# A change to a kernel

A Trainium2 kernel in raw Bass. Each change is traced through the code before it is run; then its result is given, and at the end why.

## The inputs

From the reference program:

~~~python
D_MODEL = 1024
BATCH = 1
SEQ = 1024
DEPTH = 2
DEC_BATCH = 1
DEC_SEQ = 32
PAST_LEN = 512
CHUNK = 64
QBLOCK = 128
N_A = DEPTH // 2
N_B = DEPTH - N_A
H_A = 8
DK_A = D_MODEL // (2 * H_A)
DV_A = D_MODEL // H_A
QK_A = H_A * DK_A
V_A = H_A * DV_A
IN_A = 2 * QK_A + 2 * V_A + 2 * H_A
H_B = 8
HD_B = D_MODEL // (2 * H_B)
K_B = H_B * 2 * HD_B
V_B = H_B * 2 * HD_B
Q_B = H_B * 2 * HD_B
D_FF = 4 * D_MODEL
EPS = 1e-6
NEG_INF = -1e30
kernel_name = 'yoco_mlstm_diffattn_stream_step'
_drawn_inputs = setup_inputs
def setup_inputs(seed: int = 0) -> dict:
    key = jax.random.key(seed)
    ks = jax.random.split(key, 32)
    def nrm(k, shape, scale):
        return jax.random.normal(k, shape, jnp.float32) * scale
    return {
        'x_prompt': nrm(ks[0], (BATCH, SEQ, D_MODEL), 1.0),
        'x_sample': nrm(ks[1], (DEC_BATCH, DEC_SEQ, D_MODEL), 1.0),
        'cache_k': nrm(ks[2], (DEC_BATCH, PAST_LEN, H_B, 2, HD_B), 1.0),
        'cache_v': nrm(ks[3], (DEC_BATCH, PAST_LEN, H_B, 2 * HD_B), 1.0),
        'state_c': nrm(ks[4], (N_A, DEC_BATCH, H_A, DK_A, DV_A), 0.5),
        'state_n': nrm(ks[5], (N_A, DEC_BATCH, H_A, DK_A), 0.5),
        'state_m': nrm(ks[6], (N_A, DEC_BATCH, H_A), 1.0),
        'w_in_a': nrm(ks[7], (N_A, D_MODEL, IN_A), D_MODEL ** -0.5),
        'b_i_a': nrm(ks[8], (N_A, H_A), 0.1),
        'b_f_a': 3.0 + nrm(ks[9], (N_A, H_A), 0.5),
        'g_h_a': 1.0 + nrm(ks[10], (N_A, V_A), 0.02),
        'w_out_a': nrm(ks[11], (N_A, V_A, D_MODEL), V_A ** -0.5),
        'g_kv': 1.0 + nrm(ks[12], (D_MODEL,), 0.02),
        'w_kv': nrm(ks[13], (D_MODEL, K_B + V_B), D_MODEL ** -0.5),
        'w_q_b': nrm(ks[14], (N_B, D_MODEL, Q_B), D_MODEL ** -0.5),
        'lambda_q1': nrm(ks[15], (N_B, HD_B), 0.1),
        'lambda_k1': nrm(ks[16], (N_B, HD_B), 0.1),
        'lambda_q2': nrm(ks[17], (N_B, HD_B), 0.1),
        'lambda_k2': nrm(ks[18], (N_B, HD_B), 0.1),
        'g_sub_b': 1.0 + nrm(ks[19], (N_B, V_B), 0.02),
        'w_o_b': nrm(ks[20], (N_B, V_B, D_MODEL), V_B ** -0.5),
        'g_mix_pre': 1.0 + nrm(ks[21], (DEPTH, D_MODEL), 0.02),
        'g_mix_post': 1.0 + nrm(ks[22], (DEPTH, D_MODEL), 0.02),
        'g_ffn_pre': 1.0 + nrm(ks[23], (DEPTH, D_MODEL), 0.02),
        'g_ffn_post': 1.0 + nrm(ks[24], (DEPTH, D_MODEL), 0.02),
        'w_up': nrm(ks[25], (DEPTH, D_MODEL, D_FF), D_MODEL ** -0.5),
        'w_down': nrm(ks[26], (DEPTH, D_FF, D_MODEL), D_FF ** -0.5),
    }
def setup_inputs(seed=0):
    import zlib
    import numpy as np
    out = dict(_drawn_inputs(seed))
    spreads = {}
    factors = {'g_h_a': 3.607,
     'g_kv': 2.857,
     'lambda_k2': 3.9,
     'g_sub_b': 5.544,
     'g_mix_post': 2.903,
     'g_ffn_pre': 3.21,
     'g_ffn_post': 3.373}
    for name, (base, spread) in spreads.items():
        noise = np.random.default_rng([zlib.crc32(name.encode()), seed]).standard_normal(out[name].shape)
        drawn = base * np.exp(spread * noise) if base else spread * noise
        out[name] = __import__('jax').numpy.asarray(drawn.astype(out[name].dtype))
    for name, factor in factors.items():
        out[name] = (out[name] * factor).astype(out[name].dtype)
    return out
~~~

## The kernel

This version passes the check below. Parts that the changes do not touch are left out, as marked.

~~~python
from contextlib import ExitStack
import math
import concourse.bass as bass
from concourse import mybir
F32 = mybir.dt.float32
F32R = mybir.dt.float32r
ALU = mybir.AluOpType
ACT = mybir.ActivationFunctionType
AX = mybir.AxisListType.X
P = 128
D = 1024
KB = D // P
SEQ, DEC = 1024, 32
T = SEQ + DEC
NG = 3
G = T // NG
# ... lines 17 to 21 left out
NCH = NT + 1
NPAIR = H // 2
DFF = 4 * D
FFG = DFF // 512
# ... lines 26 to 42 left out
G_KV = G_MLP0 + 36 * FFG
G_Q = G_KV + NG * N_KV
# ... lines 45 to 50 left out
def stream_step(nc, x_prompt, x_sample, cache_k, cache_v, state_c, state_n, state_m, w_in, b_i, b_f, g_h, w_out,
# ... lines 52 to 54 left out
    with ExitStack() as ctx:
# ... lines 56 to 68 left out
        RB = sb("RB", [P, T])
# ... lines 70 to 101 left out
        with ExitStack() as sc:
# ... lines 103 to 110 left out
            MT = sb("MT", [P, 2, G], F32, sc)
            M2 = sb("M2", [P, 2, G], F32, sc)
# ... lines 113 to 137 left out
        PS = ctx.enter_context(nc.psum_tensor("PS", [P, 8, 512], F32))
        def gcol(name, k):
            j = GAINS.index(name) * KB
            return GN[:, j + k:j + k + 1] if isinstance(k, int) else GN[:, bass.ds(k + j, 1)]
        def grp(g):
            return slice(g * G, (g + 1) * G)
        def spare(e, mlp):
            if mlp:
                c = slice(2 * G, 2 * G + 256)
                return XH[:, 4 * e:4 * e + 4, c], XL[:, 4 * e:4 * e + 4, c]
            c = slice(e * G, e * G + 256)
# ... lines 149 to 151 left out
        def kv_stage(n):
            return STG[:, n % 4, :] if n % 4 < 2 else STG2[:, n % 4 - 2, :]
# ... lines 154 to 217 left out
                return AS[self.f, self.slot, c:c + w]
            def total(self, m):
                return SM[self.f, self.hp, m, self.i:self.i + 1]
            def first_map(self):
                return P0[self.f, self.third, 0:self.keys]
            def second_map(self):
                return P1[self.f, self.par, 0:self.keys]
        FILL = (2, 3, 4, 5, 6, 7)
        TAKE = (4, 6, 8)
        OUT_ROUND = (6, 7, 8)
        ATT_SET = 8
        PH = {n: i + 1 for i, n in enumerate(PHASES)}
# ... lines 230 to 239 stand in the diff
            def __init__(self, name):
                self.b, self.mlp = BOUNDS[name], name in MLP_BOUND
                if self.mlp:
                    self.order = [(o, g) for g in range(NG) for o in range(KB)]
                else:
                    self.order = [(o, g) for o in range(4) for g in range(NG)]
                    self.order += [(o, g) for g in range(NG) for o in range(4, KB)]
                self.first = 0 if self.mlp else 12
                self.per = 8 if self.mlp else 4
            def adds(self, i):
                return 21 * self.b + sum(o > 0 for o, g in self.order[:i + 1])
            def whole(self, g):
                return self.adds(self.order.index((KB - 1, g)))
            def reuse(self, i):
                o, g = self.order[i]
# ... lines 255 to 260 stand in the diff
                return range(self.steps(23)[-1] + 1, 24)
            def at(self, n):
                return self.first + (n if self.mlp else n // 2)
        @block.sync
        def _(sp):
            gains_in, consts = sem("gains_in"), sem("consts")
            for j, (w, r) in enumerate([(g_mix_pre, 0), (g_mix_post, 16), (g_ffn_pre, 32), (g_ffn_post, 48)]):
                sp.dma_start(gain_rows[r:r + 16, :], w.rearrange("l (k p) -> (l k) p", p=P)).then_inc(gains_in, 16)
            sp.dma_start(gain_rows[64:72, :], g_kv.rearrange("(k p) -> k p", p=P)).then_inc(gains_in, 16)
            sp.dma_start(gain_rows[72:80, :], g_h.rearrange("l (k p) -> (l k) p", p=P)).then_inc(gains_in, 16)
            sp.dma_start(gain_rows[80:88, :], g_sub.rearrange("l (k p) -> (l k) p", p=P)).then_inc(gains_in, 16)
            x_t = x_prompt[0].rearrange("(t p) n -> t p n", p=P)
            for j in range(4):
# ... lines 274 to 322 left out
            order = [Chunk(n // 2, n % 2) for n in range(NCH)]
            for n in range(NT):
                unit_weights(19 + n)
                chunk_loads(order[n], order[n + 1], order[n + 2] if n + 2 < NCH else None)
# ... lines 327 to 343 left out
        def _(pe):
            mm_done, bank_free, w_lo = sem("mm_done"), sem("bank_free"), sem("w_lo")
# ... lines 346 to 349 left out
            def unit(s, w_count, g0, behind=None):
                pe.wait_ge(w_lo, w_count)
                for g in range(NG):
                    bank = PS[:, 3 * s + g, 0:G]
                    pe.wait_ge(bank_free, g0 + (g + 1))
                    for k in range(KB):
                        ws = slice(k * P, k * P + P)
                        mm = three(bank, WH[:, s, ws], WL[:, s, ws], XH[:, k, grp(g)], XL[:, k, grp(g)],
                                   k == 0, k == KB - 1)
                    mm.then_inc(mm_done, 1)
# ... lines 360 to 365 left out
            def first_pair(u0, g0, split, n=2, behind=None):
                pe.wait_ge(w_lo, u0 + n)
                pe.wait_ge(bank_free, g0 + 3 * n)
                for k in range(KB):
                    pe.wait_ge(sem("x_lo"), KB * SPLITS[split] + k + 1)
                    ws = slice(k * P, k * P + P)
                    for s in range(n):
                        for g in range(NG):
                            mm = three(PS[:, 3 * s + g, 0:G], WH[:, s, ws], WL[:, s, ws], XH[:, k, grp(g)],
                                       XL[:, k, grp(g)], k == 0, k == KB - 1)
                            if k == KB - 1:
                                mm.then_inc(mm_done, 1)
                    if behind is not None:
                        behind(k)
            def sums(name, what, total, count):
                pe.wait_ge(sem(total), count)
                for c, t0, L in pieces(int(what[1])):
                    mm = pe.matmul(PS[0:L, 7, c:c + 1], SQ[:, t0:t0 + L], ones[:, :], start=True, stop=True)
                mm.then_inc(sem("tok_sum"), 1)
            def spread(name, what):
                n = stat(name, what)
                pe.wait_ge(sem("tok_pow"), n + 1)
                pe.wait_ge(sem("rb"), 3 + n)
                for p, (c, t0, L) in enumerate(pieces(int(what[1]))):
                    mm = pe.matmul(PS[:, 6, p * P:p * P + L], TV[0:L, 2, c:c + 1].to_broadcast([L, P]), ident[0:L, 0:L],
                                   start=True, stop=True)
                mm.then_inc(sem("tok_spread"), 1)
            def y_sums(name, g):
                it = Items(name)
                sums(name, f"y{g}", "yq_add", it.whole(g))
            def x_sums(name, g):
                sums(name, f"x{g}", "xq_add", 21 * BOUNDS[name] + 7 * g + 7)
            def along(name, half_item):
                for n, g in ((20, 0), (36, 1)):
                    if half_item == n:
# ... lines 401 to 407 stand in the diff
                        spread(name, "x0")
            def spread_first():
                pe.wait_ge(sem("n0_pow"), 1)
                for t in range(NCH):
                    L = P if t < NT else DEC
                    if t == NT:
                        pe.wait_ge(sem("rb"), 1)
                    mm = pe.matmul(PS[:, 6 + t // 4 % 2, (t % 4) * P:(t % 4) * P + L],
                                   TV[0:L, 2, t:t + 1].to_broadcast([L, P]), ident[0:L, 0:L], start=True, stop=True)
                    if t % 4 == 3 or t == NT:
                        mm.then_inc(sem("n0_spread"), 1)
            barrier(pe, PH["load"])
            pe.wait_ge(sem("gains_in"), 16 * 7)
# ... lines 421 to 438 left out
            for g in range(NG):
                pe.wait_ge(sem("x_lo0"), -(-(g + 1) * G // P))
                for k in range(KB):
                    mm = three(PS[0:40, 5 - g, 0:G], WGH[:, k, :], WGL[:, k, :], XH[:, k, grp(g)], XL[:, k, grp(g)],
# ... lines 443 to 506 left out
            def fill(C, g):
                s = (C.par + 1) % 2
                pe.wait_ge(w_lo, C.n + (FILL0 + 1))
                pe.wait_ge(bank_free, 3 * C.n + (RING + 3 * FILL0 + g))
                for k in range(KB):
                    ws = slice(k * P, k * P + P)
                    mm = three(PS[:, 7, 0:G], WH[:, s, ws], WL[:, s, ws], XH[:, k, grp(g)], XL[:, k, grp(g)],
                               k == 0, k == KB - 1)
                mm.then_inc(mm_done, 1)
# ... lines 516 to 528 left out
            pe.wait_ge(bank_free, RING + 3 * FILL0)
# ... lines 530 to 540 left out
            def out_last(name, u0, g0):
                for u in (2, 3):
                    unit(u % 2, u0 + u + 1, g0 + 3 * u)
                for g in range(NG):
                    for u in range(4, KB):
# ... lines 546 to 548 left out
                        pe.wait_ge(bank_free, g0 + 12 + t + 1)
                        for k in range(KB):
# ... lines 551 to 554 left out
                            mm = three(PS[:, t % 6, 0:G], wh, wl, XH[:, k, grp(g)], XL[:, k, grp(g)], k == 0, k == KB - 1)
                            if k == 3:
                                along(name, 4 * t + 2)
                        mm.then_inc(mm_done, 1)
                        along(name, 4 * t + 4)
            first_pair(U_OUT, G_OUT, "h")
            out_last("b0", U_OUT, G_OUT)
            def boundary(name, u0, g0):
                b, nu = BOUNDS[name], UNITS_AT[name]
                for g in range(NG):
                    for s in range(nu):
                        if g == 0:
                            pe.wait_ge(w_lo, u0 + s + 1)
                        pe.wait_ge(bank_free, g0 + nu * g + s + 1)
                        for k in range(KB):
                            if s == 0:
                                pe.wait_ge(sem("bx_lo"), 24 * b + 8 * g + k + 1)
                            ws = slice(k * P, k * P + P)
                            wh, wl = (WH[:, s, ws], WL[:, s, ws]) if s < 2 else spare_block(s - 2 if name == "b1" else s, k)
                            mm = three(PS[:, (nu * g + s) % 6, 0:G], wh, wl, XH[:, k, grp(g)], XL[:, k, grp(g)],
                                       k == 0, k == KB - 1)
                            if (g, s, k) == (0, 0, 5):
# ... lines 577 to 585 stand in the diff
                    if g == 0:
                        x_sums(name, 2)
                    if g == 1:
                        spread(name, "x2")
                if name == "b1":
                    unit(0, u0 + 5, g0 + 12, last_stat)
                else:
                    unit(1, u0 + 4, g0 + 9, last_stat)
            def mlp(l, u0, g0):
                def group(j, first=False):
                    for m in range(4 if first else 0, 4):
                        unit(m % 2, 8 * j + (u0 + m + 1), 36 * j + (g0 + 3 * m))
                    for d in range(4):
                        s = d % 2
                        pe.wait_ge(w_lo, 8 * j + (u0 + 5 + d))
                        for b in range(2):
                            for g in range(NG):
                                pe.wait_ge(bank_free, 36 * j + (g0 + 12 + 6 * d + 3 * b + g + 1))
                                for k in range(4):
# ... lines 605 to 608 left out
                                    mm = three(PS[:, 3 * b + g, 0:G], WH[:, s, ws], WL[:, s, ws],
                                               HH[:, k, grp(g)], HL[:, k, grp(g)], k == 0, k == 3)
                                mm.then_inc(mm_done, 1)
# ... lines 612 to 614 left out
                j, name = FFG - 1, ("b1", "b3")[l]
                for m in range(4):
                    unit(m % 2, 8 * j + (u0 + m + 1), 36 * j + (g0 + 3 * m))
                for g in range(NG):
                    for d in range(4):
                        for b in range(2):
# ... lines 621 to 623 left out
                            pe.wait_ge(bank_free, 36 * j + (g0 + 12 + i + 1))
                            for k in range(4):
# ... lines 626 to 632 left out
                                mm = three(PS[:, i % 6, 0:G], wh, wl, HH[:, k, grp(g)], HL[:, k, grp(g)], k == 0, k == 3)
                            mm.then_inc(mm_done, 1)
                            along(name, 2 * i + 2)
            boundary("b0", U_MLP0, G_MLP0)
            mlp(0, U_MLP0, G_MLP0)
            boundary("b1", U_KV, G_KV)
            def row_op(q):
                v, r = q // 3, q % 3
                pe.wait_ge(bank_free, RING + G_KV + (9 + v if v < 4 else 3 * v + 3))
                pe.wait_ge(sem("kv_rows"), max(q - 1, 0))
                if r == 2:
                    mm = pe.transpose(PS[0:DEC, 6 + q % 2, 0:P], kv_stage(v)[:, SEQ:T], ident[:, :])
                else:
                    for t in range(4):
                        c = (4 * r + t) * P
                        mm = pe.transpose(PS[:, 6 + q % 2, t * P:t * P + P], kv_stage(v)[:, c:c + P], ident[:, :])
# ... lines 649 to 654 left out
            for n in range(5, N_KV - 1):
                unit(n % 2, U_KV + n + 1, G_KV + 3 * n, rows_behind(n))
            n = N_KV - 1
            pe.wait_ge(w_lo, U_KV + n + 1)
            pe.wait_ge(bank_free, G_KV + 3 * n + 3)
            for k in range(KB):
                ws = slice(k * P, k * P + P)
                for g in range(NG):
                    mm = three(PS[:, 3 + g, 0:G], WH[:, 1, ws], WL[:, 1, ws], XH[:, k, grp(g)], XL[:, k, grp(g)],
                               k == 0, k == KB - 1)
                    if k == KB - 1:
                        mm.then_inc(mm_done, 1)
# ... lines 667 to 675 left out
            def att_scores(t, first):
# ... lines 677 to 679 left out
                if t.i == 0:
                    pe.wait_ge(bank_free, 3 * t.h + (RING + G_Q + 3))
# ... lines 682 to 732 left out
            def att_fill(q, t):
                s = (t.hp + 1) % 2
                i0 = 12 * FILL.index(t.i)
# ... lines 736 to 740 left out
                if i0 % 24 == 0:
                    pe.wait_ge(bank_free, 6 * q + (RING + unit0 + g))
                for k in range((i0 % 24) // 3, (i0 % 24) // 3 + 4):
                    ws = slice(k * P, k * P + P)
                    mm = three(PS[:, 7, 0:G], WH[:, s, ws], WL[:, s, ws], XH[:, k, grp(g)], XL[:, k, grp(g)],
                               k == 0, k == KB - 1)
                if i0 % 24 == 12:
                    mm.then_inc(mm_done, 1)
            def att_cache(q, t):
                pe.wait_ge(sem("ck_in"), 32 * q + (16 * t.hp + 16))
                pe.wait_ge(bank_free, 6 * q + (RING + G_Q + 3 * (t.hp + 1)))
# ... lines 752 to 754 left out
            def att_turn_of_loop(q, first=False, last=False):
                for m in range(TPT + (3 if last else 0)):
# ... lines 757 to 761 left out
                    if m < TPT and t.i in OUT_ROUND and not (first and t.hp == 0):
                        att_out(t.h - 1, 1 - t.hp, OUT_ROUND.index(t.i), t.n - 3)
# ... lines 764 to 767 left out
                    if not (first and m < 3):
                        o = Tile(q, m - 3)
                        if m < TPT and t.i in OUT_ROUND and not (first and t.hp == 0):
                            pe.wait_ge(sem("a_otc"), 3 * t.h + (OUT_ROUND.index(t.i) - 2))
# ... lines 772 to 781 left out
            out_last("b2", U_WO, G_WO)
            boundary("b2", U_MLP1, G_MLP1)
            mlp(1, U_MLP1, G_MLP1)
            def out_rows(t):
                L = P if t < NT else DEC
                pe.wait_ge(sem("x_new"), 72 + 8 * (-(-(t * P + L) // G)))
                if t < 3:
                    pe.wait_ge(bank_free, RING + G_MLP1 + 36 * FFG)
# ... lines 790 to 799 left out
            y_sums("b3", 2)
            out_rows(2)
            spread("b3", "y2")
# ... lines 803 to 805 left out
        def _(act):
            mm_done, bank_free, w_hi = sem("mm_done"), sem("bank_free"), sem("w_hi")
            def split_hi(s, u2, g):
                act.wait_ge(sem(f"w_in{s}"), 16 * u2 + 16)
                if g is not None:
                    act.wait_ge(mm_done, g)
                act.activation(WH[:, s, :], WR[:, s, :], ACT.Copy).then_inc(w_hi, 1)
            def split_spare(e, u2, g, mlp):
                act.wait_ge(sem(f"w_in{e % 2}"), 16 * u2 + 16)
                act.wait_ge(mm_done, g)
                act.activation(spare(e, mlp)[0], raw_in(e % 2), ACT.Copy).then_inc(w_hi, 1)
            def take_first():
                for b, c in enumerate((slice(0, 512), slice(512, SEQ), slice(SEQ, T))):
                    act.wait_ge(sem("n0_spread"), b + 1)
                    act.activation(RB[:, c], PS[:, 6 + b % 2, 0:c.stop - c.start], ACT.Copy).then_inc(sem("rb"), 1)
            def take_rms(name, what):
                act.wait_ge(sem("tok_spread"), stat(name, what) + 1)
                act.activation(RB[:, grp(int(what[1]))], PS[:, 6, 0:G], ACT.Copy).then_inc(sem("rb"), 1)
            def square(it, i, freed):
                o, g = it.order[i]
                ps = PS[:, i % 6, 0:G]
                if it.mlp:
                    act.wait_ge(bank_free, freed + i + 1)
                else:
                    act.wait_ge(mm_done, freed - RING + i + 1)
                if it.reuse(i) is not None:
                    act.wait_ge(sem("yq_add"), it.reuse(i))
                act.activation(SQ[:, grp(g)] if o == 0 else STG[:, o % 2, grp(g)], Y[:, o, grp(g)] if it.mlp else ps,
                               ACT.Square).then_inc(sem("squared"), 1)
                if not it.mlp:
                    act.activation(Y[:, o, grp(g)], ps, ACT.Copy).then_inc(bank_free, 1)
            def x_step(name, j, pre):
                b, g, k = BOUNDS[name], j // KB, j % KB
                act.wait_ge(sem("x_new"), 24 * b + j + 1)
                act.activation(XH[:, k, grp(g)], X[:, k, grp(g)], ACT.Copy, scale=gcol(pre, k)).then_inc(sem("bx_hi"), 1)
                if k >= 3:
                    act.wait_ge(sem("xq_add"), 21 * b + 7 * g + k - 2)
                act.activation(SQ[:, grp(g)] if k == 0 else STG[:, k % 2, grp(g)], X[:, k, grp(g)], ACT.Square)\
                    .then_inc(sem("squared_x"), 1)
            def last_pass(name, pre, freed, u0, done):
                it = Items(name)
# ... lines 847 to 853 stand in the diff
                    if pre and i == it.at(18):
                        split_hi(0, u0 // 2, done[0])
# ... lines 856 to 870 stand in the diff
            act.activation(GN[:, :], PS[:, 7, 0:88], ACT.Copy).then_inc(sem("gains"), 1)
            def weights_hi():
                split_hi(0, 0, None)
                act.wait_ge(sem("wg_in"), 16)
                act.wait_ge(sem("wg_zero"), 2)
                act.activation(WGH[:, :, 0:8], WG[:, :, 0:8], ACT.Copy).then_inc(sem("wg_hi"), 1)
                act.activation(WGH[:, :, 32:40], WG[:, :, 8:16], ACT.Copy).then_inc(sem("wg_hi"), 1)
            def tile(t):
                return (slice(t * P, t * P + P), P) if t < NT else (slice(SEQ, T), DEC)
            def x_tile(t):
                c, L = tile(t)
                act.wait_ge(sem(f"x_in{t % 4}"), 16 * (t // 4) + 16)
                if t:
# ... lines 884 to 903 left out
            def stored_unit(i, s, n3, dst):
                act.wait_ge(bank_free, n3 + (RING + 3))
# ... lines 906 to 1027 left out
            def out_dense(name, g0, u0, pre, u1, g1):
# ... lines 1029 to 1037 left out
                last_pass(name, pre, RING + g0, u1, (g0 + 21, g0 + 22))
            act.wait_ge(sem("st_out"), 128)
            act.wait_ge(sem("m_st"), 32)
            out_dense("b0", G_OUT, U_OUT, "ffn_pre0", U_MLP0, G_MLP0)
            def mlp(l, u0, g0):
                def half(j, n, m, g):
                    act.wait_ge(bank_free, RING + 36 * j + (g0 + n + 1))
                    act.activation(HH[:, m, grp(g)], MT[:, n % 2, :], ACT.Square).then_inc(sem("h_hi"), 1)
                def up(j, first=False):
                    if first:
                        for n in range(9):
                            if n == 6:
                                split_hi(1, u0 // 2 + 1, g0 + 8)
                                take_rms(("b0", "b2")[l], "x2")
# ... lines 1052 to 1069 left out
                last_pass(("b1", "b3")[l], ("kv", None)[l], RING + g1, (U_KV, None)[l], (g1 + 18, g1 + 20))
            mlp(0, U_MLP0, G_MLP0)
# ... lines 1072 to 1090 left out
            def keys_out(n):
                act.wait_ge(bank_free, RING + G_KV + (9 + n if n < 4 else 3 * n + 3))
                store(n % 4, kT_s[n], kv_stage(n), "kt_st")
            def queries_in(k):
                act.wait_ge(sem("kv_last"), k + 1) if k < KB - 1 else act.wait_ge(mm_done, G_KV + 3 * N_KV)
# ... lines 1096 to 1107 left out
            split_hi(0, U_KV // 2 + 2, G_KV + 9)
            split_hi(1, U_KV // 2 + 2, G_KV + 10)
            take_rms("b1", "x2")
            for n in range(4):
                keys_out(n)
            for n in range(4, N_KV - 1):
# ... lines 1114 to 1117 left out
                split_hi(n % 2, (U_KV + n) // 2 + 1, G_KV + 3 * n + 3)
# ... lines 1119 to 1132 left out
            split_hi(1, (U_KV + N_KV) // 2, G_KV + 3 * N_KV)
# ... lines 1134 to 1192 left out
            def att_turn_of_loop(q, first=False, last=False):
                for m in range(TPT + (2 if last else 0)):
# ... lines 1195 to 1198 left out
                    if out:
                        if t.i == OUT_ROUND[0]:
                            act.wait_ge(sem("o_st"), 16 * (t.h - 1))
                        att_out(t.h - 1, OUT_ROUND.index(t.i), OTS)
# ... lines 1203 to 1221 left out
            out_dense("b2", G_WO, U_WO, "ffn_pre1", U_MLP1, G_MLP1)
            mlp(1, U_MLP1, G_MLP1)
# ... lines 1224 to 1230 left out
            take_rms("b3", "y2")
# ... lines 1232 to 1234 left out
        def _(dve):
            mm_done, bank_free, w_hi, w_lo = sem("mm_done"), sem("bank_free"), sem("w_hi"), sem("w_lo")
# ... lines 1237 to 1239 left out
            def split_spare(e, u1, mlp):
                dve.wait_ge(w_hi, u1)
                hi, lo = spare(e, mlp)
                dve.tensor_tensor(lo, raw_in(e % 2), hi.bitcast(F32), ALU.subtract).then_inc(w_lo, 1)
            def token_var(name, what):
                n, g = stat(name, what), int(what[1])
                dve.wait_ge(sem("tok_sum"), n + 1)
                dve.tensor_scalar(TV[:, 1, 3 * g:3 * g + 2], PS[:, 7, 3 * g:3 * g + 2], EPS, None, ALU.add)
                dve.tensor_scalar(TV[0:G - 2 * P, 1, 3 * g + 2:3 * g + 3], PS[0:G - 2 * P, 7, 3 * g + 2:3 * g + 3], EPS, None,
                                  ALU.add).then_inc(sem("tok_var"), 1)
            def rms_ready(name, what):
                dve.wait_ge(sem("rb"), 3 + stat(name, what) + 1)
            def step_lo(name, j, pre):
                g, k = j // KB, j % KB
                dve.wait_ge(sem("bx_hi"), 24 * BOUNDS[name] + j + 1)
                dve.scalar_tensor_tensor(XL[:, k, grp(g)], X[:, k, grp(g)], gcol(pre, k), XH[:, k, grp(g)].bitcast(F32),
                                         ALU.mult, ALU.subtract).then_inc(sem("bx_lo"), 1)
            def x_step(name, j, post, pre):
                g, k, n = j // KB, j % KB, 24 * BOUNDS[name] + j + 1
                if k == 0:
                    rms_ready(name, f"y{g}")
                for b in range(0 if k == 0 else k + 1, min(k + 2, KB)):
                    dve.tensor_tensor(Y[:, b, grp(g)], Y[:, b, grp(g)], RB[:, grp(g)], ALU.mult).then_inc(sem("y_scaled"), 1)
                dve.wait_ge(sem("y_scaled"), n)
                dve.scalar_tensor_tensor(X[:, k, grp(g)], Y[:, k, grp(g)], gcol(post, k), X[:, k, grp(g)], ALU.mult, ALU.add)\
                    .then_inc(sem("x_new"), 1)
                if pre and j:
                    step_lo(name, j - 1, pre)
            def add_square(it, i):
                o, g = it.order[i]
                if o:
                    dve.wait_ge(sem("squared"), 24 * it.b + i + 1)
                    dve.wait_ge(sem("yq_add"), it.adds(i) - 1)
                    dve.tensor_tensor(SQ[:, grp(g)], SQ[:, grp(g)], STG[:, o % 2, grp(g)], ALU.add)\
                        .then_inc(sem("yq_add"), 1)
            def add_x(it, j):
                g, k = j // KB, j % KB
                if k:
                    dve.wait_ge(sem("squared_x"), 24 * it.b + j + 1)
                    dve.wait_ge(sem("xq_add"), 21 * it.b + 7 * g + k - 1)
                    dve.tensor_tensor(SQ[:, grp(g)], SQ[:, grp(g)], STG[:, k % 2, grp(g)], ALU.add)\
                        .then_inc(sem("xq_add"), 1)
            def last_pass(name, post, pre, done, u0):
                it = Items(name)
                if not it.mlp:
                    add_square(it, it.first - 1)
                for i in range(it.first, 24):
                    o, g = it.order[i]
                    if it.mlp:
                        dve.wait_ge(mm_done, done + i + 1)
                        y = Y[:, o, grp(g)]
                        dve.tensor_tensor(y, y, PS[:, i % 6, 0:G], ALU.add).then_inc(bank_free, 1)
# ... lines 1292 to 1298 stand in the diff
                        if pre and j:
                            add_x(it, j - 1)
                    if pre and i == it.at(19 if it.mlp else 20):
                        split_lo(0, u0 + 1)
                    if pre and i == it.at(21):
# ... lines 1304 to 1320 stand in the diff
            def x_lo(k, gain, name):
                dve.wait_ge(sem("x_hi"), KB * SPLITS[name] + k + 1)
                if gain is None:
                    dve.tensor_tensor(XL[:, k, :], Y[:, k, :], XH[:, k, :].bitcast(F32), ALU.subtract)\
                        .then_inc(sem("x_lo"), 1)
                    return
                src = X[:, k, :] if name != "wo" else STG[:, k % 2, :] if k < KB - 2 else OTS if k < KB - 1 else OTL
                dve.scalar_tensor_tensor(XL[:, k, :], src, gcol(gain, k), XH[:, k, :].bitcast(F32),
                                         ALU.mult, ALU.subtract).then_inc(sem("x_lo"), 1)
            dve.memset(TV[:, :, :], 1.0)
            dve.memset(half[:, :], -0.5)
            dve.memset(mean_eps[:, 0:1], 1.0 / P)
            dve.memset(mean_eps[:, 1:2], EPS)
            dve.memset(ones[:, :], 1.0 / D)
            dve.sem_inc(bank_free, RING)
# ... lines 1336 to 1338 left out
            dve.tensor_scalar(GN[:, 80:88], GN[:, 80:88], 1.0 - LAM_INIT, None, ALU.mult)
# ... lines 1340 to 1346 left out
            def x_tile(t):
# ... lines 1348 to 1353 left out
                g0 = GAINS.index("mix_pre0") * KB
                dve.tensor_tensor(XG[:, t % 2, :, 0:L], X[:, :, c], GN[:, g0:g0 + KB].unsqueeze(2).to_broadcast([P, KB, L]),
                                  ALU.mult).then_inc(sem("x_scaled"), 1)
# ... lines 1357 to 1369 left out
            dve.tensor_scalar(TV[:, 1, :], TV[:, 0, :], 1.0 / D, EPS, ALU.mult, ALU.add).then_inc(sem("n0_var"), 1)
# ... lines 1371 to 1376 left out
            ln(dve.tensor_tensor(lam_in[:, 0, :], lam_in[:, 0, :], lam_in[:, 1, :], ALU.mult))
            ln(dve.tensor_tensor(lam_in[:, 2, :], lam_in[:, 2, :], lam_in[:, 3, :], ALU.mult))
# ... lines 1379 to 1382 left out
            for g in range(NG):
                dve.wait_ge(sem("gates_mm"), g + 1)
                dve.tensor_tensor(rows[0:H, R_LI, grp(g)], PS[0:H, 5 - g, 0:G], RB[0:H, grp(g)], ALU.mult)\
                    .then_inc(sem("gates_read"), 1)
                dve.tensor_tensor(rows[0:H, R_LF, grp(g)], PS[32:40, 5 - g, 0:G], RB[0:H, grp(g)], ALU.mult)\
                    .then_inc(sem("gates_read"), 1)
            def take(s, g, n):
                dve.wait_ge(mm_done, n)
                dve.tensor_tensor(STG[:, s, grp(g)], PS[:, 3 * s + g, 0:G], RB[:, grp(g)], ALU.mult)\
                    .then_inc(bank_free, 1)
# ... lines 1393 to 1409 left out
            gl(dve.tensor_scalar(gg, lf, -1.0, None, ALU.mult))
# ... lines 1411 to 1417 left out
            gl(dve.tensor_tensor_scan(fc, RST[:, :], lf, 0.0, ALU.mult, ALU.add))
# ... lines 1419 to 1446 left out
            def inter(C):
# ... lines 1448 to 1451 left out
                dve.tensor_tensor(QI[:, :, C.f], CH[:, C.par, 0:4, C.f], QI[:, :, C.f], ALU.mult).then_inc(sem("c_qi"), 1)
# ... lines 1453 to 1458 left out
            def weighted(C):
                dve.wait_ge(sem("c_scores"), C.n + 1)
                dve.wait_ge(sem("c_dt"), 8 * C.n + 8)
                for a in range(2):
                    dve.scalar_tensor_tensor(SD[C.f, a:H:2, C.f], PS[C.f, 3 + a, 0:4 * C.L].rearrange("p (h t) -> p h t", h=4),
                                             K_SCALE, DT[C.f, a:H:2, C.f], ALU.mult, ALU.mult).then_inc(sem("c_sd"), 1)
                dve.wait_ge(sem("c_kn"), C.n + 1)
                k3 = KN[C.f, :].rearrange("p (h d) -> p h d", h=H)
                dve.tensor_tensor(k3, k3, DT[C.f, :, C.L - 1:C.L].to_broadcast([C.L, H, DK]), ALU.mult)\
# ... lines 1468 to 1471 left out
            def denominator(C):
                dve.wait_ge(sem("c_qn"), 4 * C.n + 8)
                cl(C, 1, dve.scalar_tensor_tensor(C.number(4), C.number(2), -1.0, C.number(2), ALU.mult, ALU.max))
                cl(C, 2, dve.tensor_tensor(C.number(4), C.number(4), C.number(1), ALU.max))
                cl(C, 3, dve.reciprocal(C.number(3), C.number(4)))
            def update(C):
                S = C.state
                dve.wait_ge(sem("c_kv"), C.n + 1)
                for p in range(NPAIR):
                    new = PS[:, 3 + p // 3, (p % 3) * (DV + 1):(p % 3 + 1) * (DV + 1)]
                    dve.scalar_tensor_tensor(S[:, p, :], S[:, p, :], DEC4[:, p:p + 1], new, ALU.mult, ALU.add)\
                        .then_inc(sem("c_upd"), 1)
            def variance(C):
                dve.wait_ge(sem("c_sn"), C.n + 1)
                cl(C, 4, dve.reduce_sum(C.number(4), SN[C.f, :, :], AX))
                cl(C, 5, dve.tensor_tensor(C.number(5), C.number(3), C.number(3), ALU.mult))
                cl(C, 6, dve.tensor_tensor(C.number(5), C.number(5), C.number(4), ALU.mult))
                cl(C, 7, dve.tensor_scalar(C.number(5), C.number(5), 1.0 / DV, EPS, ALU.mult, ALU.add))
            def normed(C):
                dve.wait_ge(sem("c_pow"), C.n + 1)
                cl(C, 8, dve.tensor_tensor(C.number(7), C.number(6), C.number(3), ALU.mult))
                dve.tensor_tensor(HN[C.f, :, :], HN[C.f, :, :], C.number(7).unsqueeze(2).to_broadcast([C.L, H, DV]),
                                  ALU.mult).then_inc(sem("c_hs"), 1)
# ... lines 1495 to 1498 left out
            def take_o(C, g):
# ... lines 1500 to 1502 left out
                dve.wait_ge(mm_done, 3 * C.n + (3 * FILL0 + g + 1))
                dve.tensor_tensor(STG[:, s, grp(g)], PS[:, 7, 0:G], RB[:, grp(g)], ALU.mult).then_inc(bank_free, 1)
# ... lines 1505 to 1537 left out
            for k in range(KB):
# ... lines 1539 to 1541 left out
                dve.scalar_tensor_tensor(Y[:, k, :], Y[:, k, :], gcol("h", k), OG[:, k % 4, :], ALU.mult, ALU.mult)\
# ... lines 1543 to 1546 left out
            def out_dense(name, u0, g0, post, pre, u1):
# ... lines 1548 to 1557 left out
                last_pass(name, post, pre, g0, u1)
            out_dense("b0", U_OUT, G_OUT, "mix_post0", "ffn_pre0", U_MLP0)
            def mlp(l, u0, g0):
                def spot(n, first):
                    return (n % 3, n // 3, n % 6) if first and n < 9 else (n // 3, n % 3, n % 6)
                def low(j, n, first=False):
# ... lines 1564 to 1566 left out
                    dve.tensor_tensor(HL[:, m, grp(g)], M2[:, n % 2, :], HH[:, m, grp(g)].bitcast(F32), ALU.subtract)\
                        .then_inc(sem("h_lo"), 1)
                def up(j, first=False):
                    name = ("b0", "b2")[l]
                    for n in range(12):
# ... lines 1572 to 1574 left out
                        if first and n == 6:
                            split_lo(1, u0 + 4)
                            token_var(name, "x2")
                        if first and n < 9 and m == 0:
                            rms_ready(name, f"x{g}")
                        dve.wait_ge(mm_done, 36 * j + (g0 + n + 1))
                        dve.scalar_tensor_tensor(MT[:, n % 2, :], PS[:, bank, 0:G], 0.0, RB[:, grp(g)], ALU.max, ALU.mult)\
                            .then_inc(bank_free, 1)
# ... lines 1583 to 1585 left out
                def group(j, first=False):
                    up(j, first)
                    for d in range(4):
                        split_lo((d + 1) % 2, 8 * j + (u0 + d + 6))
                        for b in range(2):
                            for g in range(NG):
                                n = 12 + 6 * d + 3 * b + g
                                dve.wait_ge(mm_done, 36 * j + (g0 + n + 1))
                                y = Y[:, 2 * d + b, grp(g)]
                                if first:
                                    dve.tensor_copy(y, PS[:, 3 * b + g, 0:G]).then_inc(bank_free, 1)
                                else:
                                    dve.tensor_tensor(y, y, PS[:, 3 * b + g, 0:G], ALU.add).then_inc(bank_free, 1)
                group(0, first=True)
                with dve.Fori(1, FFG - 1) as j:
                    group(j)
                j = FFG - 1
                up(j)
                split_lo(1, 8 * j + (u0 + 6))
                for e in range(2):
                    split_spare(e, 8 * j + (u0 + 7 + e), True)
                last_pass(("b1", "b3")[l], ("ffn_post0", "ffn_post1")[l], ("kv", None)[l], 36 * j + g0 + 12, (U_KV, None)[l])
            mlp(0, U_MLP0, G_MLP0)
            for n in range(12):
                s, g = n % 4, n // 4
                if n == 8:
                    split_lo(0, U_KV + 5)
                    split_lo(1, U_KV + 6)
                    token_var("b1", "x2")
                if s == 0:
                    rms_ready("b1", f"x{g}")
                dve.wait_ge(mm_done, G_KV + n + 1)
                dve.tensor_tensor(kv_stage(s)[:, grp(g)], PS[:, n % 6, 0:G], RB[:, grp(g)], ALU.mult).then_inc(bank_free, 1)
            def kv_unit(n, ahead=True):
                dve.wait_ge(sem("kv_turned"), 3 * (n - 3))
                if n < H + 4:
                    dve.wait_ge(sem(f"kt_st{n % 4}"), 16 * (n // 4))
                for g in range(NG):
                    if g == 2 and ahead:
                        split_lo(n % 2, U_KV + n + 3)
                    dve.wait_ge(mm_done, G_KV + 3 * n + g + 1)
                    dve.tensor_tensor(kv_stage(n)[:, grp(g)], PS[:, 3 * (n % 2) + g, 0:G], RB[:, grp(g)], ALU.mult)\
                        .then_inc(bank_free, 1)
            for n in range(4, N_KV - 1):
                kv_unit(n)
            for k in range(KB):
                x_lo(k, "mix_pre1", "n2")
            kv_unit(N_KV - 1, False)
            split_lo(1, U_KV + N_KV + 2)
# ... lines 1635 to 1637 left out
            def take_q(g, n, s, bank):
                dve.wait_ge(mm_done, n)
                dve.scalar_tensor_tensor(QQ[:, s, grp(g)], PS[:, bank, 0:G], ATT_SCALE, RB[:, grp(g)],
                                         ALU.mult, ALU.mult).then_inc(bank_free, 1)
# ... lines 1642 to 1656 left out
            def att_share(t):
# ... lines 1658 to 1660 left out
                dve.scalar_tensor_tensor(t.number(3), t.total(0), t.number(2), lam[t.f, 5:6], ALU.mult, ALU.mult)\
                    .then_inc(sem("a_c"), 1)
            def att_combine(t):
                dve.wait_ge(sem("a_c"), t.n + 1)
                dve.scalar_tensor_tensor(t.first_map(), t.second_map(), t.number(3), t.first_map(), ALU.mult, ALU.add)\
                    .then_inc(sem("a_comb"), 1)
            def att_variance(h, hp):
                s0 = SM[:, hp, 0, :]
                dve.scalar_tensor_tensor(HS[:, 1, :], s0, EPS, s0, ALU.mult, ALU.mult)
# ... lines 1670 to 1672 left out
                dve.scalar_tensor_tensor(HS[:, 2, :], HS[:, 0, :], 1.0 / P, HS[:, 1, :], ALU.mult, ALU.add)\
                    .then_inc(sem("a_var"), 1)
            def att_norm(h, hp):
                dve.wait_ge(sem("a_pow"), h + 1)
                dve.tensor_tensor(OC[:, hp, :, :], OC[:, hp, :, :], HS[:, 3, :].unsqueeze(2).to_broadcast([P, NCH, P]),
                                  ALU.mult).then_inc(sem("a_on"), 1)
# ... lines 1679 to 1681 left out
            def att_turn_of_loop(q, first=False, last=False):
                for m in range(TPT + (4 if last else 0)):
# ... lines 1684 to 1686 left out
                    if m < TPT:
                        if t.i in TAKE and not (last and t.hp == 1):
                            g = TAKE.index(t.i)
# ... lines 1690 to 1708 left out
            out_dense("b2", U_WO, G_WO, "mix_post1", "ffn_pre1", U_MLP1)
            mlp(1, U_MLP1, G_MLP1)
# ... lines 1711 to 1714 left out
        def _(pool):
            def token_pow(name, what):
                n, g = stat(name, what), int(what[1])
# ... lines 1718 to 1729 left out
            barrier(pool, PH["load"])
            pool.wait_ge(sem("n0_var"), 1)
            pool.tensor_tensor(TV[:, 2, :], TV[:, 1, :], half[:, :], ALU.pow).then_inc(sem("n0_pow"), 1)
            pool.wait_ge(sem("gates_read"), 6)
            pool.memset(mask[:, :], 0.0).then_inc(sem("sel"), 1)
            pool.wait_ge(sem("sel"), 1)
            pool.affine_select(out=mask[:, :], in_=mask[:, :], compare_op=ALU.is_ge, fill=NEG, base=0,
                               pattern=[[1, LC]], channel_multiplier=-1).then_inc(sem("sel"), 1)
            def chunk_pow(C):
                pool.wait_ge(sem("c_den"), 8 * C.n + 7)
                pool.tensor_tensor(C.number(6), C.number(5), half[C.f, 0:H], ALU.pow).then_inc(sem("c_pow"), 1)
            with pool.Fori(0, NT // 2) as i:
                for m in range(2):
# ... lines 1743 to 1749 stand in the diff
                def group(j, first=False):
                    for n in range(12):
                        if first and n == 6:
                            token_pow(("b0", "b2")[l], "x2")
                        pool.wait_ge(sem("bank_free"), RING + 36 * j + (g0 + n + 1))
                        pool.tensor_tensor(M2[:, n % 2, :], MT[:, n % 2, :], MT[:, n % 2, :], ALU.mult)\
                            .then_inc(sem("h_sq"), 1)
                group(0, True)
                with pool.Fori(1, FFG) as j:
                    group(j)
            boundary("b0")
            mlp(0, G_MLP0)
            boundary("b1")
# ... lines 1763 to 1785 left out
            boundary("b2")
            mlp(1, G_MLP1)
            boundary("b3", False)
# ... lines 1789 to 1812 left out
~~~

## The check

Each version is built for the chip and then run in the instruction-level simulator with its race detector on. The run must end, and the outputs must be finite and agree with the reference within bounds. A version can fail by a data race, a semaphore race, a deadlock, NaN or inf, wrong values, a read of memory that it has not written, or a refusal by the build. The simulator fills memory that was never written with NaN and refuses most reads of bytes that still belong to an earlier tile.

## Change 1, to the kernel above

~~~diff
--- before.py
+++ after.py
@@ -230,10 +230,12 @@
         SPLITS = {n: i for i, n in enumerate(["h", "n2", "wo"])}
         BOUNDS = {n: i for i, n in enumerate(["b0", "b1", "b2", "b3"])}
         MLP_BOUND = ("b1", "b3")
+        STATS = {"b0": ("y0", "y1", "x0", "y2", "x1", "x2"), "b1": ("y0", "y1", "y2", "x0", "x1", "x2"),
+                 "b3": ("y0", "y1", "y2")}
+        STATS["b2"] = STATS["b0"]
         UNITS_AT = {"b0": 3, "b1": 4, "b2": 3}
         def stat(name, what):
-            order = ("y0", "y1", "x0", "y2", "x1", "x2") if name != "b3" else ("y0", "y1", "y2")
-            return 6 * BOUNDS[name] + order.index(what)
+            return 6 * BOUNDS[name] + STATS[name].index(what)
         def pieces(g):
             return [(3 * g + p, g * G + p * P, min(P, G - p * P)) for p in range(3)]
         class Items:
@@ -255,6 +257,8 @@
                 return self.adds(self.order.index((o - 2, g))) if o > 2 else None
             def steps(self, i):
                 i -= self.first
+                if self.b == BOUNDS["b1"]:
+                    return [(i - 11) // 2] if i >= 11 and i % 2 else []
                 js = [i - 11] if self.mlp else [2 * i - 10, 2 * i - 9]
                 return [j for j in js if j >= 0]
             def rest(self):
@@ -401,7 +405,7 @@
                         y_sums(name, g)
                     if half_item == n + 2:
                         spread(name, f"y{g}")
-                if name != "b3":
+                if name in ("b0", "b2"):
                     if half_item == 44:
                         x_sums(name, 0)
                     if half_item == 46:
@@ -577,9 +581,14 @@
                                 y_sums(name, 2)
                             if (g, s, k) == (0, 1, 1):
                                 spread(name, "y2")
-                            if (g, s, k) == (1, 0, 5):
+                            if name == "b1":
+                                if (g, s, k) == (0, 2, 1):
+                                    x_sums(name, 0)
+                                if (g, s, k) == (0, 2, 5):
+                                    spread(name, "x0")
+                            if (g, s, k) == ((1, 1, 5) if name == "b1" else (1, 0, 5)):
                                 x_sums(name, 1)
-                            if (g, s, k) == (1, 1, 2):
+                            if (g, s, k) == ((1, 2, 2) if name == "b1" else (1, 1, 2)):
                                 spread(name, "x1")
                         mm.then_inc(mm_done, 1)
                 def last_stat(g):
@@ -847,7 +856,7 @@
                 for i in range(it.first, 24):
                     square(it, i, freed)
                     for n, what in ((10, "y0"), (18, "y1"), (22, "x0")):
-                        if i == it.at(n) and (pre or what != "x0"):
+                        if i == it.at(n) and (not it.mlp or what != "x0"):
                             take_rms(name, what)
                     for j in it.steps(i) if pre else ():
                         x_step(name, j, pre)
@@ -856,15 +865,14 @@
                     if pre and i == it.at(20):
                         split_hi(1, u0 // 2, done[1])
                 for j in it.rest() if pre else ():
-                    if j == 16:
-                        take_rms(name, "y2")
-                    if j == 15:
+                    if j == (8 if it.mlp else 15):
                         split_spare(0 if it.mlp else 2, u0 // 2 + 1, 0, False)
-                    if j == 18 and it.mlp:
+                    if j == 10 and it.mlp:
                         split_spare(1, u0 // 2 + 1, 0, False)
+                    for n, what in ((10, "y2"), (13, "x0"), (20, "x1")) if it.mlp else ((16, "y2"), (21, "x1")):
+                        if j == n:
+                            take_rms(name, what)
                     x_step(name, j, pre)
-                    if j == 20:
-                        take_rms(name, "x1")
             act.sem_inc(sem("x_cp_a"), 2)
             barrier(act, PH["load"])
             act.wait_ge(sem("gains_turned"), 1)
@@ -1292,7 +1300,7 @@
                     if i > it.first:
                         add_square(it, i - 1)
                     for n, what in ((9, "y0"), (17, "y1"), (21, "x0")):
-                        if i == it.at(n) and (pre or what != "x0"):
+                        if i == it.at(n) and (not it.mlp or what != "x0"):
                             token_var(name, what)
                     for j in it.steps(i):
                         x_step(name, j, post, pre)
@@ -1304,17 +1312,16 @@
                         split_lo(1, u0 + 2)
                 add_square(it, 23)
                 for j in it.rest():
-                    if pre and j == 16:
+                    if pre and j == (9 if it.mlp else 16):
                         split_spare(0 if it.mlp else 2, u0 + 3, False)
-                    if pre and j == 19 and it.mlp:
+                    if pre and j == 11 and it.mlp:
                         split_spare(1, u0 + 4, False)
                     x_step(name, j, post, pre)
                     if pre:
                         add_x(it, j - 1)
-                    if j == 14:
-                        token_var(name, "y2")
-                    if pre and j == 20:
-                        token_var(name, "x1")
+                    for n, what in ((8, "y2"), (11, "x0"), (18, "x1")) if pre and it.mlp else ((14, "y2"), (20, "x1")):
+                        if j == n and (pre or what == "y2"):
+                            token_var(name, what)
                 if pre:
                     step_lo(name, 23, pre)
                     add_x(it, 23)
@@ -1743,7 +1750,7 @@
                     chunk_pow(Chunk(i, m))
             chunk_pow(Chunk(NT // 2, 0))
             def boundary(name, pre=True):
-                for what in ("y0", "y1", "x0", "y2", "x1", "x2") if pre else ("y0", "y1", "y2"):
+                for what in STATS[name]:
                     if what != "x2" or name == "b1":
                         token_pow(name, what)
             def mlp(l, g0):
~~~

### Trace

1. The hunks, in order.
 - `STATS` gives b1 the order y0, y1, y2, x0, x1, x2. `stat` indexes it, so the counts on `tok_sum`, `tok_var`, `tok_pow`, `tok_spread` and `rb` shift for b1 only.
 - `Items.steps` for b1: one x step at each odd i from 11.
 - PE `along`: x0 sums and spread only for b0 and b2.
 - PE `boundary`: for b1, x0 sums at (0,2,1), x0 spread at (0,2,5), x1 sums at (1,1,5), x1 spread at (1,2,2). Banks 7 and 6.
 - ACT `last_pass`: x0 leaves the i loop for b1 and b3. In the rest loop, spare splits are at j = 8 and 10, and `take_rms` at j = 10 (y2), 13 (x0), 20 (x1).
 - DVE `last_pass`: x0 leaves its loop likewise. Spare splits at j = 9 and 11, `token_var` after j = 8, 11 and 18.
 - Pool `boundary` walks `STATS[name]`.

2. Steps by hand for b1 (`first` = 0). i = 11 gives [0], i = 17 gives [3], i = 23 gives `(23-11)//2` = [6]. Even i give nothing. `rest()` is `range(7, 24)`. Every j from 0 to 23 occurs once, in the same order on ACT and DVE. b3 keeps `[i - 11]`, with rest 13 to 23.

3. Do all engines keep the same statistic order? DVE: y0 (i = 9), y1 (17), then y2, x0, x1 in the rest loop, x2 in the kv loop at n = 8. ACT: y0 (10), y1 (18), then y2, x0, x1, x2. PE: y0 and y1 in `along`, y2 at (0,0,5)/(0,1,1), then x0, x1, and x2 in `last_stat`. Pool follows STATS. The orders agree, and each PE spread stands between two sums, so a later sum cannot write bank 7 before the earlier `token_var` has read it: `spread` waits `tok_pow`.

4. y2. PE at (0,0,5) has waited `bx_lo` 24+6, which is `step_lo(5)`, issued in DVE `x_step(6)` at i = 23. Its `yq_add` wait, `whole(2)`, is met by `add_square(it, 23)` just before the rest loop. DVE at j = 7 and 8 needs `rb` for y1 and ACT steps up to 7, all available. `token_var` y2 after j = 8 then has its sum. The spread at (0,1,1) first needs `bx_lo` 24+8, `step_lo(7)`, done within j = 8. ACT takes y2 at j = 10. This part advances.

5. Spare splits. ACT at j = 8 writes a spare region with an mm_done wait of 0. Could PE still be reading the region for the down projection? ACT has already passed `act.wait_ge(bank_free, freed + i + 1)` for i = 23, and DVE gives that increment after `dve.wait_ge(mm_done, done + i + 1)`; the last MLP matmul is complete. The lines naming the region are left out, but those matmuls are done whichever it is. `w_hi` order is units 0, 1, spare 0, spare 1, and DVE follows it.

6. x0. PE at s = 2 waits `w_lo` u0+3, from DVE j = 9, which waits ACT's split at j = 8. At (0,2,1) `x_sums` waits `xq_add` 21+7, from `add_x(7)` at j = 8. DVE `token_var` x0 after j = 11 has its sum. Between (0,2,1) and (0,2,5) PE has no other wait, since `bx_lo` is waited only for s = 0. ACT takes x0 at j = 13. Apart from that sum, DVE at j = 10 to 13 waits on other engines only for ACT's steps up to 12 and its spare split at j = 10, and ACT's y2 take at 10 is met. Progress holds.

7. x1 sums. s = 3 needs `w_lo` u0+4, from DVE j = 11. g = 1, s = 0 needs `bx_lo` up to 24+16, which is `step_lo(15)` at DVE j = 16. That step needs `rb` for y2, already taken. (1,1,5) needs `xq_add` 21+14, from `add_x(15)` at j = 16. For the bank, `pe.wait_ge(bank_free, g0 + nu * g + s + 1)` with nu = 4 is g0+6. So `token_var` x1 after j = 18 passes.

8. The x1 spread is now at (1,2,2), inside the k loop of g = 1, s = 2. The wait above that loop becomes g0 + 4 + 2 + 1 = g0+7. Who gives that count? `bank_free` starts at RING (`dve.sem_inc(bank_free, RING)`) and grows one per released item. The definition of RING is left out, but the six banks of `(nu * g + s) % 6` mean that item n needs item n-6 released, so RING is 6; a smaller RING would only make the wait stricter. Thus g0+7 means RING + G_KV + 1: all MLP items released and item 0 of the kv units also. PE needs this because position 6 reuses bank 0, which item 0 occupies.

9. Who releases item 0? The DVE loop `for n in range(12)` after `mlp(0, U_MLP0, G_MLP0)`, with `.then_inc(bank_free, 1)`. It stands after the whole of DVE's b1 `last_pass`. ACT's `square` increments `bank_free` only for `not it.mlp`, so it supplies none here.

10. Can DVE finish `last_pass` without the x1 spread? At j = 21 DVE calls `step_lo(name, 20, pre)`, which waits `bx_hi` at 24·1 + 20 + 1 = 45. That count is ACT's `x_step(20)`.
 On ACT, at j = 20, the new loop runs `take_rms(name, "x1")` before `x_step(name, j, pre)`. `take_rms` does `act.wait_ge(sem("tok_spread"), stat(name, what) + 1)`, with stat = 6+4 = 10, so 11. The eleventh `tok_spread` increment is PE's x1 spread at (1,2,2).

11. The cycle closes: PE before (1,2,·) waits for `bank_free` from DVE's kv item 0; DVE stands in j = 21 waiting for `bx_hi` 45; ACT stands before `x_step(20)` waiting for `tok_spread` 11; that is PE's increment after its bank wait. Each queue runs its waits in program order, so none can pass its own. Might x1's spread be reached without the wait? The wait precedes `for k in range(KB)`, and the spread sits at k = 2, so no.

12. Was this cycle absent before? The old spread stood at (1,1,2), whose bank wait is g0+6, met by the MLP releases alone. Moving it from s = 1 to s = 2 crossed from the sixth bank to the seventh use, and the take moved ahead of `x_step(20)`.

13. Remaining places. For b0 and b2, ACT's x1 take before `x_step(21)` is the same point as after `x_step(20)`, and their PE positions are unchanged. b3 on DVE uses (14, y2), with x1 excluded by `what == "y2"`. These hold.

14. The stop in the b1 boundary depends on no timing; it is met on every schedule, in the first kv items and before any later stage. No race or wrong access was found ahead of it. The forecast is a deadlock among PE, ACT and DVE over the x1 statistic of b1.

Verdict before the run: it deadlocks (chance of passing: 3 in 100).

### Result

The version deadlocked.

~~~text
DeadlockException: Deadlock detected!
simulate(): machine quiescent with 34 timeline(s) still parked — deadlock:
  core 0 I-11680: parked on SemWait { wait: SyncWait { sync_type: semaphore, id: 156, ant_name: Some("tok_spread"), wait_mode: sem_ge_imm, wait_value: Some(11), wait_reg: None }, receive_overhead_ns: 8 }
  core 0 I-15022: parked on SemWait { wait: SyncWait { sync_type: semaphore, id: 213, ant_name: Some("bx_hi"), wait_mode: sem_ge_imm, wait_value: Some(45), wait_reg: None }, receive_overhead_ns: 7 }
  core 0 I-17240: parked on SemWait { wait: SyncWait { sync_type: semaphore, id: 237, ant_name: Some("tok_var"), wait_mode: sem_ge_imm, wait_value: Some(12), wait_reg: None }, receive_overhead_ns: 35 }
[cut]
~~~

## Trying a fix

Step 11 found this cycle: `tok_spread` 11 is ACT's x1 take, `bx_hi` 45 is DVE's `step_lo(20)`, `tok_var` 12 is Pool's later x2 wait. The list is cut. The x1 spread must precede the g0+7 wait, so it belongs in s = 1, behind its sums.

~~~diff
--- before.py
+++ after.py
@@ -589,5 +589,5 @@
                             if (g, s, k) == ((1, 1, 5) if name == "b1" else (1, 0, 5)):
                                 x_sums(name, 1)
-                            if (g, s, k) == ((1, 2, 2) if name == "b1" else (1, 1, 2)):
+                            if (g, s, k) == ((1, 1, 6) if name == "b1" else (1, 1, 2)):
                                 spread(name, "x1")
                         mm.then_inc(mm_done, 1)
~~~

The spread at (1,1,6) stands under the g0+6 wait, which MLP releases meet. It needs `tok_pow` 11, which follows `token_var` after DVE j = 18, and `rb` 13, given by ACT's x0 take at j = 13; neither needs x1. ACT then passes j = 20 and DVE reaches kv item 0. The x2 statistic keeps its place. The remaining risk is a hidden race around the earlier spare splits, whose region is in left-out lines; it looks small. Chance of passing: 89 in 100.

The patched version passed the check.

The pass confirms that the x1 spread at `(1, 1, 6)` ends the deadlock; the patched version was not run on a chip. It cures the fault. It gives up the spread's place in unit 2 and leaves one k block between sums and spread, where change 1 had five. "must precede" is too wide: a take behind `x_step(23)` would also break the cycle by the printed waits, but was not run.

## Why change 1 failed

A spread on which the next release depends has to stand ahead of the bank wait that needs this release. The rule comes from the code's own waits, since each engine passes its waits in program order. Before the change, the x1 spread at `(1, 1, 2)` stood behind count G_KV+6, which the MLP releases meet without any kv item. A chip would hang too (not run): the Trainium skill's "Debugging Trainium Hangs" page names unsatisfiable semaphore waits as a cause.

The trace in hindsight. The forecast was right, and by the real cause. Steps 8 to 11 decided it, and they hold.

Step 1 is false in a detail: "x0 leaves the i loop for b1 and b3". With `pre` None, the old test `(pre or what != "x0")` already kept x0 out for b3; only b1 changes. The DVE bullet's "likewise" repeats the slip.

Step 12 names two moves, but the take's move ahead of `x_step(20)` was not needed for the stop. With the take behind that step, ACT would still owe `x_step(21)` and DVE would stand one step later. The patched version keeps the take where change 1 put it and passes.

RING's definition is left out; step 8 inferred 6 from `% 6` and noted that a smaller value only makes the wait stricter. Step 5's spare region is also left out. Its argument that the MLP matmuls are done does not need it, but another user of that region cannot be ruled out from the printed lines; there the safety of the earlier splits, which the patch keeps, rests on the passing check. The failing run bears out step 7: Pool had gone on to wait for x2's variance, so x1's had been reached.

To carry over. When a statistic's spread moves to a later unit of a banked ring, recompute the bank wait ahead of it and find where its releaser stands in program order. Check whether that engine must first wait, directly or through another engine, for the moved spread.
